# A change to a kernel

A Trainium2 kernel in raw Bass for eight cores. Each change is traced through the code before it is run; then its result is given, and at the end why.

## The inputs

From the reference program:

~~~python
D_MODEL = 1024
BATCH = 8
SEQ = 2048
DEPTH = 2
HEAD_DIM = 64
CONV_CH = D_MODEL // 4
LRU_WIDTH = D_MODEL // 4
LRU_HEADS = LRU_WIDTH // HEAD_DIM
ATT_WIDTH = D_MODEL // 2
ATT_HEADS = ATT_WIDTH // HEAD_DIM
D_MIX = CONV_CH + LRU_WIDTH + ATT_WIDTH
D_IN_PROJ = 2 * CONV_CH + 2 * LRU_WIDTH + 3 * ATT_WIDTH
IN_SPLITS = (CONV_CH, 2 * CONV_CH, 2 * CONV_CH + LRU_WIDTH, 2 * CONV_CH + 2 * LRU_WIDTH,
             2 * CONV_CH + 2 * LRU_WIDTH + ATT_WIDTH, 2 * CONV_CH + 2 * LRU_WIDTH + 2 * ATT_WIDTH)
CONV_KERNEL = 31
LRU_CONV_KERNEL = 4
LRU_C = 8.0
DILATED_PATTERNS = ((128, 1), (512, 4), (2048, 16))
ROPE_THETA = 10000.0
N_MEM = 256
MEM_HEADS = 4
MEM_HEAD_DIM = D_MODEL // MEM_HEADS
D_FF = 2816
FFN_CONV_KERNEL = 3
EPS = 1e-6
def setup_inputs(seed: int = 0) -> dict:
    key = jax.random.key(seed)
    ks = iter(jax.random.split(key, 40))
    L = DEPTH
    f32 = jnp.float32
    def nrm(shape, fan_in):
        return jax.random.normal(next(ks), shape, f32) * (fan_in ** -0.5)
    def gain(shape):
        return 1.0 + 0.05 * jax.random.normal(next(ks), shape, f32)
    def bias(shape):
        return 0.02 * jax.random.normal(next(ks), shape, f32)
    x = jax.random.normal(next(ks), (BATCH, SEQ, D_MODEL), f32)
    mem = jax.random.normal(next(ks), (BATCH, N_MEM, D_MODEL), f32)
    u = jax.random.uniform(next(ks), (L, LRU_WIDTH), f32, 0.9, 0.999)
    a0 = u ** (1.0 / LRU_C)
    lru_lambda = jnp.log(a0) - jnp.log1p(-a0)
    blk = LRU_WIDTH // LRU_HEADS
    return {
        "x": x,
        "mem": mem,
        "g_mix_pre": gain((L, D_MODEL)),
        "w_in": nrm((L, D_MODEL, D_IN_PROJ), D_MODEL),
        "conv_w": nrm((L, CONV_KERNEL, CONV_CH), CONV_KERNEL),
        "conv_b": bias((L, CONV_CH)),
        "conv_ln_g": gain((L, CONV_CH)),
        "conv_ln_b": bias((L, CONV_CH)),
        "lru_conv_w": nrm((L, LRU_CONV_KERNEL, LRU_WIDTH), LRU_CONV_KERNEL),
        "lru_conv_b": bias((L, LRU_WIDTH)),
        "lru_w_a": nrm((L, LRU_HEADS, blk, blk), blk),
        "lru_b_a": bias((L, LRU_WIDTH)),
        "lru_w_i": nrm((L, LRU_HEADS, blk, blk), blk),
        "lru_b_i": bias((L, LRU_WIDTH)),
        "lru_lambda": lru_lambda,
        "w_out": nrm((L, D_MIX, D_MODEL), D_MIX),
        "g_mix_post": gain((L, D_MODEL)),
        "g_mem_pre": gain((L, D_MODEL)),
        "g_mem_kv": gain((L, D_MODEL)),
        "w_mem_q": nrm((L, D_MODEL, D_MODEL), D_MODEL),
        "w_mem_kv": nrm((L, D_MODEL, 2 * D_MODEL), D_MODEL),
        "w_mem_o": nrm((L, D_MODEL, D_MODEL), D_MODEL),
        "g_mem_post": gain((L, D_MODEL)),
        "g_ffn_pre": gain((L, D_MODEL)),
        "w_up": nrm((L, D_MODEL, 2 * D_FF), D_MODEL),
        "ffn_conv_w": nrm((L, FFN_CONV_KERNEL, 2 * D_FF), FFN_CONV_KERNEL),
        "ffn_conv_b": bias((L, 2 * D_FF)),
        "w_down": nrm((L, D_FF, D_MODEL), D_FF),
        "g_ffn_post": gain((L, D_MODEL)),
    }
~~~

## The kernel

This version passes the check below. Parts that the changes do not touch are left out, as marked.

~~~python
import contextlib
import numpy as np
import concourse.bass as bass
import concourse.mybir as mybir
from concourse.bass_utils import run_bass_kernel_spmd
F32 = mybir.dt.float32
BF16 = mybir.dt.bfloat16
AF = mybir.ActivationFunctionType
ALU = mybir.AluOpType
S = 2048
D = 1024
NL = 2
TB = 512
NTB = 4
NMEM = 256
DFF = 2816
NGC = 22
HT = 1024
# ... lines 19 to 21 left out
PC = {}
# ... lines 23 to 29 left out
NPAR = -(-_o // 8) * 8
# ... lines 31 to 36 left out
def tbs(tb):
    return slice(tb * TB, (tb + 1) * TB)
def hts(h):
    return slice(h * HT, (h + 1) * HT)
# ... lines 41 to 48 left out
    def hit(self, sem, *events, by=1):
        self.count[sem] += by
        for e in events:
            self.spot[e] = (sem, self.count[sem])
        return self.handles[sem], by
    def due(self, engine, *events):
        args = []
        for e in events:
            if self.past is None:
                continue
            sem, value = self.past.spot[e]
            if self.seen.get((engine, sem), 0) < value:
                self.seen[(engine, sem)] = value
                args.append((self.handles[sem], value))
        return args
# ... lines 64 to 89 left out
class Weave:
    def __init__(self):
        self.sides = []
    def add(self, side, delay=0, every=1):
# ... lines 94 to 120 left out
        self.index = {w: n for n, w in enumerate(self.order)}
# ... lines 122 to 124 left out
def program(nc, bk, wts, dr, sb, psum):
    ps = [psum[:, b * TB:(b + 1) * TB] for b in range(8)]
    XH, HH, PAR, MSK, MEAN, IDENT, CST = (sb[n] for n in ("XH", "HH", "PAR", "MSK", "MEAN", "IDENT", "CST"))
    SQY, SQX, RS, WS = (sb[n] for n in ("SQY", "SQX", "RS", "WS"))
    WV, VS, GW, CSN, RT, QT, KT, VR, PP, P2, OS, R2, CA = (
        sb[n] for n in ("WV", "VS", "GW", "CSN", "RT", "QT", "KT", "VR", "PP", "P2", "OS", "R2", "CA"))
    UPB, STG, X4, TAPS, EYE, SGT, AC, BG, BX = (sb[n] for n in ("UPB", "STG", "X4", "TAPS", "EYE", "SGT", "AC", "BG", "BX"))
    UBS, US, T1S, T2S, T3S = (sb[n] for n in ("UBS", "US", "T1S", "T2S", "T3S"))
    SQ = SQY.rearrange("p a t -> p (a t)").rearrange("p (a t) -> p a t", a=4)
    MT, MN, KM, VM, AM, BM, PM, DN, WK, WQ, WO = (sb[n] for n in ("MT", "MN", "KM", "VM", "AM", "BM", "PM", "DN", "WK", "WQ", "WO"))
    G, WD, GT, UU, YFX, FIX = (sb[n] for n in ("G", "WD", "GT", "UU", "YFX", "FIX"))
    YFH = [HH[h].rearrange("p c t -> p (c t)").bitcast(F32).rearrange("p (c t) -> p c t", c=4) for h in range(2)]
    EPSAP, ONEAP = CST[:, 0:1], CST[:, 1:2]
    def par(l, name, i=0):
        c = PC[name] + i
        return PAR[:, l, c:c + 1]
    def pair(b):
        return psum[:, b * TB:b * TB + HT]
    def yf(h, c):
        return YFH[h][:, c, :] if c < 4 else YFX[h][:, c - 4, :]
    def mixed(kc):
        return CA[:, kc, :] if kc < 2 else (BG[:, kc - 2, :] if kc < 4 else QT[:, kc - 4, :])
    def yt(h, c):
        return YFH[h][:, c, :] if c < 4 else YFX[0][:, c - 4, :]
    def pe_stat_y(pe, nm):
        tile = ("norm", nm)
        b, emptied = bk.open_tile(tile, 2, hold=True)
        for c in range(8):
            for w in bk.due("pe", ("consts",), ("sq", nm, c), *(emptied if c == 0 else [])):
                pe.wait_ge(*w)
            for tq in range(2):
                mm = pe.matmul(ps[b + tq], MEAN, SQY[:, bk.slot("sqy", (nm, c)), tbs(tq)], start=c == 0, stop=c == 7)
            mm.then_inc(*bk.hit("full", ("sq_used", nm, c), *([("full", tile)] if c == 7 else [])))
# ... lines 158 to 167 left out
                    *bk.hit("full", ("sq_used", nm, c, tq), *([("full", tile)] if c == 7 and tq == 1 else [])))
            yield
        bk.close_tile(tile)
    def act_root(act, nm, width=HT):
# ... lines 172 to 176 left out
        act.activation(out=RS[:, slot, 0:width], in_=psum[:, b * TB:b * TB + width], func=AF.Ln, bias=EPSAP, scale=1.0).then_inc(
# ... lines 178 to 180 left out
        act.activation(out=RS[:, slot, 0:width], in_=RS[:, slot, 0:width], func=AF.Exp, scale=-0.5).then_inc(
# ... lines 182 to 185 left out
    def act_pre(act, nm):
        l, kind, h = nm
# ... lines 188 to 207 left out
    def x_made(nm, c):
        l, kind, h = nm
# ... lines 210 to 212 left out
    def h_free(nm):
        l, kind, h = nm
        return [("full", ("cs", l, h, 3, 1))] if kind == "ffn_pre" else []
    def dve_pre(dve, nm):
        l, kind, h = nm
# ... lines 218 to 224 left out
    def dve_post(dve, nm, src):
        l, kind, h = nm
        def scale(c):
# ... lines 228 to 247 left out
    def by(side, n):
# ... lines 249 to 254 left out
        for kc in range(8):
# ... lines 256 to 258 left out
        mm.then_inc(*bk.hit("full", ("full", tile), *([("w_used", w)] if used else [])))
    def pe_half(pe, tile, w, rhs, events):
        b, emptied = bk.open_tile(tile, 2)
        s = wts.slot(w)
        for tq in range(2):
            for kc in range(8):
                for x in bk.due("pe", *((("w", w), *emptied) if kc + tq == 0 else ()), *events(kc)):
                    pe.wait_ge(*x)
                mm = pe.matmul(ps[b + tq], WS[:, s, kc, :], rhs(kc, tq), start=kc == 0, stop=kc == 7)
        mm.then_inc(*bk.hit("full", ("full", tile), ("w_used", w)))
# ... lines 269 to 275 left out
    def pool_feed(pool, last):
        while wts.asked <= min(last, len(wts.order) - 1):
# ... lines 278 to 281 left out
            pool.dma_start(out=WS[:, n % 4, :, :], in_=w_source(w)).then_inc(*bk.hit("ws%d" % (n % 4), ("w", w), by=16))
            wts.asked += 1
    def h_rhs(tb):
        return lambda kc: HH[tb // 2][:, kc, tbs(tb % 2)]
    def h_events(l, kind, tb):
        return lambda kc: [("h", l, kind, kc, tb // 2)]
    def pe_proj_out(pe, weave, l, wname, kind, h, src):
        for oc in range(8):
            pe_half(pe, ("y", l, kind, h, oc), (wname, l, h, oc), lambda kc, tq: src(kc)[:, tbs(2 * h + tq)], lambda kc: [])
            weave.tick()
    def act_y(act, l, kind, h, oc, dst, before):
        tile = ("y", l, kind, h, oc)
        nm = (l, kind, h)
        slot, prev = bk.take("sqy", 2, (nm, oc))
        for w in bk.due("act", ("full", tile), *[("sq_used", *key) for key in prev]):
            act.wait_ge(*w)
        act.activation(out=SQY[:, slot, :], in_=pair(bk.bank(tile)), func=AF.Square).then_inc(*bk.hit("sq", ("sq", nm, oc)))
        for w in bk.due("act", *before):
            act.wait_ge(*w)
        act.copy(out=dst(h, oc), in_=pair(bk.bank(tile))).then_inc(*bk.hit("y", tile, ("emptied", tile)))
    def act_proj_out(act, weave, l, kind, h, free):
        for oc in range(8):
            act_y(act, l, kind, h, oc, yt, free(oc))
            weave.tick()
# ... lines 306 to 311 left out
        for i, (g, tq) in enumerate(GROUPS):
# ... lines 313 to 324 left out
        for ch in range(2):
# ... lines 326 to 332 left out
        for name, ch, w in some:
# ... lines 334 to 340 left out
        for kc in range(8):
# ... lines 342 to 344 left out
        mm.then_inc(*bk.hit("full", ("full", tile)))
    def act_project(act, weave, l, h):
# ... lines 347 to 375 left out
        for ch in range(2):
            for tq in range(2):
                tb = 2 * h + tq
                tile = ("a_gate", l, ch, tb)
                before = [("glu", l, *glu_at(4 * h + 2 * ch + tq - 2))] if 4 * h + 2 * ch + tq >= 2 else []
# ... lines 381 to 387 left out
        for tq in range(2):
# ... lines 389 to 394 left out
        for tq in range(2):
# ... lines 396 to 413 left out
        for i, (g, tq) in enumerate(GROUPS):
# ... lines 415 to 430 left out
        for ch in range(2):
            for tq in range(2):
                tb = 2 * h + tq
                tile = ("a_val", l, ch, tb)
# ... lines 435 to 463 left out
        for ch in range(2):
# ... lines 465 to 475 left out
        tb = 2 * h + tq
# ... lines 477 to 513 left out
    def sp_project(sp, l, h):
        for tq in range(2):
# ... lines 516 to 518 left out
            else:
                before = [("y_used", l - 1, "ffn_post", 0, 7)] if l else []
# ... lines 521 to 533 left out
        for i, (g, tq) in enumerate(GROUPS):
# ... lines 535 to 549 left out
        sp.dma_start(out=dr["xd"][h, c], in_=XH[h][:, c, :]).then_inc(*bk.hit("xst%d" % h, ("x_stored", l, h), by=16))
    PAIR_UNITS = [(2, g, 0) for g in range(4)] + [(pat, m, i) for m in range(4) for pat in range(2) for i in range(2)]
    UNITS = [(p,) + u for p in range(4) for u in PAIR_UNITS]
    NU = len(UNITS)
# ... lines 554 to 567 left out
        return sum(len(range(S)[queries]) for _, queries in unit_parts(u))
# ... lines 569 to 601 left out
        mm.then_inc(*bk.hit("full", ("full", tile)))
    def v_block(p, pat, n, hh):
        return VR[:, bk.slot("vr", (p, pat)), n, rows(hh)]
    def pe_values(pe, l, t):
# ... lines 606 to 629 left out
        src, _ = p_tile(l, u)
        parts = values_of(u)
        c = 0
        for j, (n, cols) in enumerate(parts):
            nq = len(range(TB)[cols])
            c += nq
            for hh in range(2):
                pe.matmul(ps[4][rows(hh), cols], v_block(p, pat, n, hh), src[:, hh, c - nq:c], start=False,
                          stop=t in LAST and j == len(parts) - 1)
            for hh in range(2):
                mm = pe.matmul(ps[5][rows(hh), cols], ones, src[:, hh, c - nq:c], start=False, stop=t in LAST and j == len(parts) - 1)
        mm.then_inc(*bk.hit("full", ("pv_done", l, u), *([("full", tile), ("full", sums)] if t in LAST else []),
                            *([("v_used", l, p, pat)] if m == 3 and i == 1 else [])))
    def pe_beside(pe, l, t):
        for tb in range(NTB):
# ... lines 645 to 658 stand in the diff
                pe_values(pe, l, t - LAG)
            pe_beside(pe, l, t)
    def pe_conv(pe, l, tb, ch, part):
        tile = ("conv", l, ch, tb)
        n = 2 * tb + ch
        if part == 0:
            b, emptied = bk.open_tile(tile, at=6 + ch)
            for w in bk.due("pe", *emptied, ("diag", l, ch), ("x4", l, n)):
# ... lines 667 to 671 left out
            mm.then_inc(*bk.hit("full", ("full", tile)))
# ... lines 673 to 677 left out
        for ch in range(2):
            mm = pe.matmul(ps[7], MEAN, SQ[:, 2 * (kind == "norm") + ch, :], start=ch == 0, stop=ch == 1)
        mm.then_inc(*bk.hit("full", ("full", tile)))
    def it_at(it):
        return it % 2, it // 2
    def pe_gates(pe, l, it):
        ch, hf = it_at(it)
        for a in range(2):
# ... lines 686 to 691 left out
            mm.then_inc(*bk.hit("full", ("full", tile), *([("lru_full", l, it)] if a else [])))
    def pe_gate(pe, l, it, n):
        ch, hf = it_at(it)
        a, tq = n // 2, n % 2
        tile = ("lru", l, it, n)
        b, emptied = bk.open_tile(tile, at=6)
        for w in bk.due("pe", *emptied, ("gw", l), ("ub", l, it)):
            pe.wait_ge(*w)
# ... lines 700 to 706 stand in the diff
                tile = ("score", l, t)
                dst, before = p_tile(l, u)
                for w in bk.due("act", ("full", tile), *before):
                    act.wait_ge(*w)
                act.activation(out=dst[:, :, 0:wd], in_=pair(bk.bank(tile)).rearrange("p (a t) -> p a t", a=2)[:, :, 0:wd], func=AF.Exp,
                               scale=0.125).then_inc(*bk.hit("pexp", ("pexp", l, t), ("emptied", tile)))
# ... lines 713 to 715 left out
    def act_den(act, l, p, m):
# ... lines 717 to 720 left out
        act.activation(out=R2[:, n % 2, :], in_=ps[5], func=AF.Ln, scale=float(D)).then_inc(*bk.hit("rinv", ("r_ln", l, p, m), ("emptied", tile)))
        for w in bk.due("act", ("r_ln", l, p, m)):
            act.wait_ge(*w)
        act.activation(out=R2[:, n % 2, :], in_=R2[:, n % 2, :], func=AF.Exp, scale=-1.0).then_inc(*bk.hit("rinv", ("rinv", l, p, m)))
    def act_beside(act, l, t):
        for tb in range(NTB):
            k = t - PERIOD * tb
# ... lines 728 to 775 stand in the diff
    def act_lambda(act, l):
        for w in bk.due("act", ("par",), ("consts",)):
            act.wait_ge(*w)
        act.activation(out=CST[:, 4:6], in_=PAR[:, l, PC["lru_lambda"]:PC["lru_lambda"] + 2], func=AF.Exp, scale=-1.0).then_inc(
            *bk.hit("lam", ("lam_e", l)))
        for w in bk.due("act", ("lam_e", l)):
            act.wait_ge(*w)
        act.activation(out=CST[:, 4:6], in_=CST[:, 4:6], func=AF.Ln, bias=ONEAP, scale=1.0).then_inc(*bk.hit("lam", ("lam_l", l)))
    def act_gates(act, l, it):
        ch, hf = it_at(it)
        for a in range(2):
# ... lines 787 to 789 left out
            act.activation(out=(T1S, T3S)[a][hf], in_=pair(bk.bank(tile)), func=AF.Exp, bias=CST[:, 8 + 2 * a + ch:9 + 2 * a + ch], scale=-1.0).then_inc(
# ... lines 791 to 795 left out
    def act_gate(act, l, it, n):
        ch, hf = it_at(it)
        a, tq = n // 2, n % 2
        tile = ("lru", l, it, n)
        for w in bk.due("act", ("full", tile), ("lam", l), *([("lru_out", l, 2)] if it == 3 else stored(l, 1))):
            act.wait_ge(*w)
        act.activation(out=(T1S, T3S)[a][hf][:, tbs(tq)], in_=ps[6], func=AF.Exp, bias=CST[:, 8 + 2 * a + ch:9 + 2 * a + ch], scale=-1.0).then_inc(
            *bk.hit("gate", ("gate_e", l, it, a), ("emptied", tile)))
    def act_gate_ln(act, l, it, a):
        t = (T1S, T3S)[a][it // 2]
        for w in bk.due("act", ("gate_e", l, it, a)):
            act.wait_ge(*w)
        act.activation(out=t, in_=t, func=AF.Ln, bias=ONEAP, scale=1.0).then_inc(*bk.hit("gate", ("gate_l", l, it, a)))
    def act_gate_exp(act, l, it):
        t = T1S[it // 2]
        for w in bk.due("act", ("gate_l", l, it, 0)):
            act.wait_ge(*w)
        act.activation(out=t, in_=t, func=AF.Exp, scale=-1.0).then_inc(*bk.hit("gate", ("gate", l, it)))
    def act_decay(act, l, it):
        ch, hf = it_at(it)
        for w in bk.due("act", ("gate", l, it)):
            act.wait_ge(*w)
        act.activation(out=T2S[hf], in_=T1S[hf], func=AF.Exp, scale=CST[:, 4 + ch:5 + ch]).then_inc(*bk.hit("decay", ("decay", l, it)))
    def act_beta(act, l, it):
        t = T1S[it // 2]
        for w in bk.due("act", ("a2", l, it)):
            act.wait_ge(*w)
        act.activation(out=t, in_=t, func=AF.Ln, bias=ONEAP, scale=-1.0).then_inc(*bk.hit("beta", ("b_ln", l, it)))
    def act_share(act, l, it):
        t = T3S[it // 2]
        for w in bk.due("act", ("share_ln", l, it)):
            act.wait_ge(*w)
        act.activation(out=t, in_=t, func=AF.Exp).then_inc(*bk.hit("beta", ("share", l, it)))
    def pool_ub(pool, l, it):
        before = [("lru_full", l, it - 1)] if it % 2 else [("full", ("norm", (l - 1, "ffn_post", 1)))] if it == 0 and l else []
        for w in bk.due("pool", ("u", l, it, 3), *before):
            pool.wait_ge(*w)
        pool.tensor_copy(out=UBS[it // 2], in_=US[it // 2]).then_inc(*bk.hit("ub", ("ub", l, it)))
    def pool_a2(pool, l, it):
        hf = it // 2
        for w in bk.due("pool", ("decay", l, it)):
# ... lines 837 to 853 stand in the diff
                        for w in bk.due("pool", ("centred", l, ch, tb), *([("full", ("norm", l, tb - 1))] if tb else [("lru_full", l, 1)])):
                            pool.wait_ge(*w)
# ... lines 856 to 862 stand in the diff
                p, m = LAST[t - LAG]
                n = 4 * p + m
                tile = ("o", l, p, m)
                for w in bk.due("dve", ("full", tile), *([("attn", l, (n - 2) // 4, (n - 2) % 4)] if n >= 2 else [("lru_out", l, 1)])):
# ... lines 867 to 869 left out
            if t - LAG - 1 in LAST:
# ... lines 871 to 874 left out
                dve.tensor_tensor(out=QT[:, p, tbs(m)], in0=OS[:, n % 2, :], in1=R2[:, n % 2, :], op=ALU.mult).then_inc(
# ... lines 876 to 885 left out
    def dve_lambda(dve, l):
# ... lines 887 to 891 left out
        dve.tensor_scalar(out=CST[:, 4:6], in0=CST[:, 4:6], scalar1=-8.0, scalar2=None, op0=ALU.mult, op1=ALU.bypass).then_inc(
            *bk.hit("lamv", ("lam", l)))
    def dve_beside(dve, l, t):
        for tb in range(NTB):
            k = t - PERIOD * tb
            if k == 19:
                for ch in range(2):
                    for w in bk.due("dve", ("full", ("mean", l, tb)), ("conv", l, ch, tb), ("mean_in", l, ch, tb)):
# ... lines 900 to 928 stand in the diff
        src = BX[:, ch, 1 + j + HT * hf:1 + j + HT * hf + HT]
        if j == 0:
            if it % 2:
                before = [("ub", l, it - 1), ("biu", l, it - 1)]
            elif hf:
                before = [*stored(l, 1), *moved(l, 1)]
            else:
                before = [("y_used", l - 1, "ffn_post", 1, 7)] if l else []
            for w in bk.due("dve", ("bpad", l), *[("bx", l, ch, tb) for tb in range(2 * hf + 2)], *before):
                dve.wait_ge(*w)
            dve.tensor_scalar(out=u, in0=src, scalar1=par(l, "lru_conv_w", 4 * ch), scalar2=par(l, "lru_conv_b", ch),
                              op0=ALU.mult, op1=ALU.add).then_inc(*bk.hit("u", ("u", l, it, 0)))
        else:
            for w in bk.due("dve", ("u", l, it, j - 1)):
                dve.wait_ge(*w)
            dve.scalar_tensor_tensor(out=u, in0=src, scalar=par(l, "lru_conv_w", 4 * ch + j), in1=u, op0=ALU.mult, op1=ALU.add).then_inc(
                *bk.hit("u", ("u", l, it, j)))
    def dve_recur(dve, l, it, n):
        ch, hf = it_at(it)
        u, t1, t2, t3 = US[hf], T1S[hf], T2S[hf], T3S[hf]
        carry = CST[:, 16 + ch:17 + ch]
        if n == 0:
            for w in bk.due("dve", ("b_ln", l, it), ("gate_l", l, it, 1)):
                dve.wait_ge(*w)
            dve.scalar_tensor_tensor(out=t3, in0=t1, scalar=0.5, in1=t3, op0=ALU.mult, op1=ALU.subtract).then_inc(*bk.hit("lru", ("share_ln", l, it)))
        elif n == 1:
            for w in bk.due("dve", ("share", l, it), ("u", l, it, 3)):
                dve.wait_ge(*w)
            dve.tensor_tensor(out=t3, in0=t3, in1=u, op=ALU.mult).then_inc(*bk.hit("lru", ("biu", l, it)))
        elif n == 2:
            for w in bk.due("dve", ("biu", l, it), ("decay", l, it), *([("carry", l, it - 2)] if hf else [])):
                dve.wait_ge(*w)
            dve.tensor_tensor_scan(out=t1, data0=t2, data1=t3, initial=carry if hf else 0.0, op0=ALU.mult, op1=ALU.add).then_inc(
                *bk.hit("lru", ("scan", l, it)))
        else:
            for w in bk.due("dve", ("scan", l, it), *[("bg", l, ch, 2 * hf + tq) for tq in range(2)]):
                dve.wait_ge(*w)
            if hf == 0:
# ... lines 967 to 986 stand in the diff
        for w in bk.due("sp", ("upad", l), *[("glu", l, ch, i) for i in range(tb + 1)], ("h", l, "mix_pre", 7, 1), *stored(l, 1), *before):
            sp.wait_ge(*w)
        for c in range(4):
            for i in range(4):
                at = 2 + i + TB * tb
                wd = TB + 28 - (i == 3)
                sp.dma_start(out=X4[32 * i:32 * i + 32, n % 3, c, 0:wd], in_=UPB[32 * c:32 * c + 32, ch, at:at + wd]).then_inc(
                    *bk.hit("xf%d" % (n % 3), ("x4", l, n), by=16))
    def sp_values(sp, l, n):
        p, pat = n // 3, (2, 0, 1)[n % 3]
        slot, prev = bk.take("vr", 5, (p, pat)) if l == 0 else (bk.slot("vr", (p, pat)), [((n - 5) // 3, (2, 0, 1)[(n - 5) % 3])] if n >= 5 else [])
        before = [("v_used", l, *key) for key in prev]
        if n == 0:
            before += [("v_out", l, blk) for blk in range(14, 16)] + [("full", ("a_val", l, 1, 1))]
        if n == 2:
            before += [("full", ("a_val", l, 1, 3))]
        for w in bk.due("sp", *before):
            sp.wait_ge(*w)
        src = dr["vd"][p]
        if pat == 0:
            src = src.rearrange("(j k) c -> k j c", k=128)
        elif pat == 1:
            src = src.rearrange("(m k r) c -> k m r c", m=4, k=128)
        else:
            src = src.rearrange("(k r) c -> k r c", k=128)
        dst = VR[:, slot, :, :]
        sp.dma_start(out=dst.rearrange("p (m r) c -> p m r c", m=4) if pat == 1 else dst, in_=src).then_inc(
            *bk.hit("vr%d" % slot, ("v_in", l, p, pat), by=16))
# ... lines 1015 to 1032 left out
    def pe_kv(pe, l, name, i):
        tile = (name, l, i)
        b, emptied = bk.open_tile(tile)
        for o in range(2):
            oc = 2 * i + o
# ... lines 1038 to 1041 left out
        mm.then_inc(*bk.hit("full", ("full", tile)))
# ... lines 1043 to 1051 left out
        mm.then_inc(*bk.hit("full", ("full", tile), *([("w_used", ("mq", l, j)) for j in (2 * hd, 2 * hd + 1)] if d else [])))
# ... lines 1053 to 1061 left out
        mm.then_inc(*bk.hit("full", ("full", tile), *([("w_used", ("mo", l, j)) for j in (2 * hd, 2 * hd + 1)] if kt else [])))
# ... lines 1063 to 1072 left out
            mm.then_inc(*bk.hit("full", ("full", tile)))
# ... lines 1074 to 1082 left out
        mm.then_inc(*bk.hit("full", ("full", tile)))
# ... lines 1084 to 1088 left out
    def pe_y_part(pe, l, h, oc, kcs, b, emptied):
        for tq in range(2):
# ... lines 1091 to 1094 left out
        if kcs[-1] == 7:
            mm.then_inc(*bk.hit("full", ("full", ("y", l, "mem_post", h, oc))))
    def pe_y(pe, weave, l, h):
# ... lines 1098 to 1103 left out
        for oc in range(2):
# ... lines 1105 to 1117 left out
        for oc in range(3, 8):
            pe_y_part(pe, l, h, oc, range(8), *bk.open_tile(("y", l, "mem_post", h, oc), 2))
            weave.tick()
    def act_kv_norm(act, l):
        nm = (l, "kv", 0)
        for c in range(8):
            slot, prev = bk.take("sqx", 4, (nm, c))
            for w in bk.due("act", ("memx", l), *[("sq_used", *key) for key in prev]):
                act.wait_ge(*w)
# ... lines 1127 to 1132 stand in the diff
        tile = (name, l, i)
        for w in bk.due("act", ("full", tile)):
            act.wait_ge(*w)
        act.copy(out=(KM if name == "km" else VM)[:, 2 * i:2 * i + 2, :].rearrange("p a t -> p (a t)"), in_=ps[bk.bank(tile)]).then_inc(
            *bk.hit(name, (name, l, i), ("emptied", tile)))
    def act_a(act, l, hd, d):
# ... lines 1139 to 1141 left out
        act.copy(out=AM[:, 4 * d:4 * d + 4, NMEM * hd:NMEM * hd + NMEM], in_=pair(bk.bank(tile)).rearrange("p (a t) -> p a t", a=4)).then_inc(
            *bk.hit("am", ("am", l, hd, d), ("emptied", tile)))
    def act_b_mem(act, l, kc):
# ... lines 1145 to 1147 left out
        act.copy(out=BM[:, kc, :], in_=pair(bk.bank(tile))).then_inc(*bk.hit("bm", ("bm", l, kc), ("emptied", tile)))
    def act_s(act, weave, l, h):
        for hd in range(4):
            for kt in range(2):
# ... lines 1152 to 1154 left out
                act.activation(out=PM[:, 2 * hd + kt, :], in_=pair(bk.bank(tile)), func=AF.Exp, scale=1.0 / 16.0).then_inc(
# ... lines 1156 to 1159 left out
    def act_den_mem(act, l, h, hd):
# ... lines 1161 to 1164 left out
        act.activation(out=DN[:, n % 2, :], in_=pair(bk.bank(tile)), func=AF.Ln, scale=float(D)).then_inc(
# ... lines 1166 to 1168 left out
        act.activation(out=DN[:, n % 2, :], in_=DN[:, n % 2, :], func=AF.Exp, scale=-1.0).then_inc(*bk.hit("den", ("den", l, h, hd)))
    def dve_kv_norm(dve, l):
        nm = (l, "kv", 0)
        for c in range(8):
            for w in bk.due("dve", ("rs", nm), ("memx", l)):
                dve.wait_ge(*w)
            dve.scalar_tensor_tensor(out=MN[:, c, :], in0=MT[:, c, :], scalar=par(l, "g_mem_kv", c), in1=RS[:, bk.slot("rs", nm), 0:NMEM],
                                     op0=ALU.mult, op1=ALU.mult).then_inc(*bk.hit("memn", ("memn", l, c), *([("rs_used", nm)] if c == 7 else [])))
# ... lines 1177 to 1182 left out
    def pool_wk(pool, l, name, i, *before):
        for w in bk.due("pool", *before):
            pool.wait_ge(*w)
        oc = 2 * i + 8 * (name == "vm")
# ... lines 1187 to 1209 left out
    DOWN = [(0, 0), (1, 0), (0, 1), (1, 1)] + [(oc, part) for oc in range(2, 8) for part in range(2)]
# ... lines 1211 to 1214 left out
        for gc, which in UP:
# ... lines 1216 to 1220 left out
        for n, (oc, part) in enumerate(DOWN):
# ... lines 1222 to 1231 left out
            mm.then_inc(*bk.hit("full", ("wd_used", l, n), *([("full", tile)] if part else [])))
            if part:
                weave.tick()
    def act_up(act, weave, l, h):
        for gc, which in UP:
# ... lines 1237 to 1245 left out
            if h:
                for w in bk.due("act", ("fix", l)):
                    act.wait_ge(*w)
                for t in range(2):
                    act.activation(out=out[:, t:t + 1], in_=psum[:, b * TB + t:b * TB + t + 1], func=AF.Identity, bias=FIX[:, cc, t:t + 1],
                                   scale=par(l, "ffn_conv_w", 3 * cc + 2))
            act.activation(out=out[:, 2 * h:HT], in_=psum[:, b * TB + 2 * h:b * TB + HT], func=AF.Identity, bias=par(l, "ffn_conv_b", cc),
                           scale=par(l, "ffn_conv_w", 3 * cc + 2)).then_inc(*bk.hit("ug", ("ug", tile)))
# ... lines 1254 to 1262 left out
        for oc in range(8):
# ... lines 1264 to 1270 left out
        for gc, which in UP:
# ... lines 1272 to 1285 left out
    def dve_fix(dve, l):
        c0 = PC["ffn_conv_w"]
        w0, w1 = PAR[:, l, c0:c0 + 132:3], PAR[:, l, c0 + 1:c0 + 132:3]
        bias = PAR[:, l, PC["ffn_conv_b"]:PC["ffn_conv_b"] + 44]
# ... lines 1290 to 1302 left out
    def pool_wd(pool, l, n):
        oc, part = DOWN[n % len(DOWN)]
        if n == 0:
            before = [("full", ("y", l, "mem_post", 1, 7))]
        else:
            before = [("wd_used", l, n - 3)] if n >= 3 else []
# ... lines 1309 to 1312 left out
    def pool_product(pool, l, h, gc):
        before = []
        if gc == 0:
            before = [("full", ("y", l, "ffn_post", 0, 7))] if h else []
# ... lines 1317 to 1333 left out
    with nc.Block() as block:
# ... lines 1335 to 1384 left out
        def _(act):
            weave = Weave()
            for l in range(NL):
                for h in range(2):
                    act_project(act, weave, l, h)
                act_mix(act, l)
                weave.add(act_kv_norm(act, l), 3)
                act_proj_out(act, weave, l, "mix_post", 0, lambda c: [])
# ... lines 1393 to 1399 stand in the diff
                    weave.tick()
                weave.finish()
                for hd in range(4):
                    for d in range(2):
                        act_a(act, l, hd, d)
                weave.add(act_pre(act, (l, "mem_pre", 1)), 1)
# ... lines 1406 to 1483 left out
        def _(sp):
# ... lines 1485 to 1495 left out
            for h in range(2):
                for c in range(8):
                    for w in bk.due("sp", ("x", (NL - 1, "ffn_post", h), c)):
                        sp.wait_ge(*w)
                    sp.dma_start(out=dr["outT"][c * 128:(c + 1) * 128, hts(h)], in_=XH[h][:, c, :]).then_inc(*bk.hit("out", ("out",), by=16))
            sp.wait_ge(bk.handles["out"], 16 * 16)
def sbuf_map(nc):
    base = -(-nc.sbuf_base // 64) * 64
    t = {}
    def put(name, shape, dtype, offset):
        n = int(np.prod(shape[1:])) * (4 if dtype == F32 else 2)
        t[name] = nc.alloc_sbuf_tensor_at(name, shape, dtype, offset=offset)[:]
        return offset + n
# ... lines 1509 to 1534 left out
    o = xb
    for name in ("U", "T1", "T2", "T3"):
        o = put(name + "b", [128, HT], F32, o)
    o = put("X4", [128, 3, 4, TB + 28], BF16, o)
# ... lines 1539 to 1545 stand in the diff
    o = put("QT", [128, 4, S], BF16, o)
    o = put("KT", [128, 4, S], BF16, o)
    put("PP", [128, 4, 2, TB], BF16, o)
    o = put("CSN", [128, 2, 2, TB], F32, o)
# ... lines 1550 to 1554 left out
    p = o
    for name in ("U", "T1", "T2", "T3"):
        p = put(name + "a", [128, HT], F32, p)
    for name in ("UB", "U", "T1", "T2", "T3"):
# ... lines 1559 to 1565 stand in the diff
    o = put("PM", [128, 8, HT], BF16, z)
    o = put("AM", [128, 8, 4 * NMEM], BF16, o)
    o = put("MN", [128, 8, NMEM], BF16, o)
    o = put("KM", [128, 8, NMEM], BF16, o)
    o = put("VM", [128, 8, NMEM], BF16, o)
    put("WO", [128, 4, 8, 128], BF16, o)
    o += 4 * HT * 4
# ... lines 1573 to 1579 stand in the diff
    put("YFX1", [128, 4, HT], F32, o)
    o = put("GT", [128, 2, HT], F32, o)
    o = put("UU", [128, 2, HT], F32, o)
    o = put("FIX", [128, 2 * NGC, 3], F32, o)
    t["YFX"] = [t["YFX0"], t["YFX1"]]
    return t
def build_once(past):
    nc = bass.Bass("TRN2", target_bir_lowering=False)
    dr = {}
    for name, shape in (("xT", [D, S]), ("memT", [D, NMEM]), ("par", [NL, 128, NPAR]), ("w_in", [NL, W_IN_EXT // 128, 128, 8, 128]),
# ... lines 1590 to 1593 left out
        dr[name] = nc.dram_tensor(name, shape, F32, kind="ExternalInput").ap()
    dr["vd"] = nc.dram_tensor("vd", [4, S, 128], BF16).ap()
    dr["xd"] = nc.dram_tensor("xd", [2, 8, 128, HT], F32).ap()
    dr["outT"] = nc.dram_tensor("outT", [D, S], F32, kind="ExternalOutput").ap()
# ... lines 1598 to 1601 left out
        bk = Book(handles, past)
# ... lines 1603 to 1622 left out
def _prep_shared(inp):
# ... lines 1624 to 1633 left out
    par = np.zeros((NL, 128, NPAR), np.float32)
# ... lines 1635 to 1652 left out
    for ch in range(2):
# ... lines 1654 to 1661 left out
        "par": par, "w_in": tile_w(w_in_ext), "gw": gw, "w_out": tile_w(f(inp["w_out"])), "w_mq": np.ascontiguousarray(f(inp["w_mem_q"]).transpose(0, 2, 1)).reshape(NL, 8, 128, 8, 128),
# ... lines 1663 to 1680 left out
~~~

## The check

Each version is built for the chip and then run in the instruction-level simulator with its race detector on. The run must end, and the outputs must be finite and agree with the reference within bounds. A version can fail by a data race, a semaphore race, a deadlock, NaN or inf, wrong values, a read of memory that it has not written, or a refusal by the build. The simulator fills memory that was never written with NaN and refuses most reads of bytes that still belong to an earlier tile.

## Change 1, to the kernel above

~~~diff
--- before.py
+++ after.py
@@ -645,14 +645,14 @@
             k = t - PERIOD * tb
             if 0 <= k < 16:
                 pe_conv(pe, l, tb, k // 8, k % 8)
-            if tb % 2 == 0 and 10 <= k < 14:
-                pe_gate(pe, l, 2 + tb // 2, k - 10)
+            if tb % 2 == 0 and 10 <= k - 2 * tb < 14:
+                pe_gate(pe, l, 2 + tb // 2, k - 2 * tb - 10)
             if k == 18:
                 pe_ln(pe, l, tb, "mean")
             if k == 22:
                 pe_ln(pe, l, tb, "norm")
     def pe_mix(pe, l):
-        for t in range(NU + 6):
+        for t in range(NU + 8):
             if t < NU:
                 pe_scores(pe, l, t)
             if LAG <= t < NU + LAG:
@@ -700,7 +700,7 @@
         pe.matmul(ps[6], GW[:, 2 * a + ch, :], UBS[hf][:, tbs(tq)], start=True, stop=True).then_inc(
             *bk.hit("full", ("full", tile), *([("lru_full", l, it)] if n == 3 else [])))
     def act_mix(act, l):
-        for t in range(NU + 6):
+        for t in range(NU + 8):
             if t < NU:
                 u = UNITS[t]
                 wd = unit_width(u)
@@ -728,48 +728,60 @@
             if k in (8, 16):
                 act_conv(act, l, tb, k // 8 - 1)
             if k == 23:
+                act_ln_log(act, l, tb)
+            if k == 24:
                 act_ln_root(act, l, tb)
-            if k in (25, 26):
-                act_silu(act, l, tb, k - 25)
+            if k in (26, 27):
+                act_silu_e(act, l, tb, k - 26)
+            if k in (28, 29):
+                act_silu_log(act, l, tb, k - 28)
+            if k in (30, 31):
+                act_silu(act, l, tb, k - 30)
             it = 2 + tb // 2
-            if tb % 2 == 0 and 10 <= k < 14:
-                act_gate(act, l, it, k - 10)
-            if tb % 2 == 0 and k == 14:
-                act_gate_ln(act, l, it, 0)
-            if tb % 2 == 0 and k == 15:
-                act_gate_exp(act, l, it)
-            if tb % 2 == 0 and k == 17:
-                act_decay(act, l, it)
-            if tb % 2 == 0 and k == 18:
-                act_gate_ln(act, l, it, 1)
-            if tb % 2 == 0 and k == 19:
-                act_beta(act, l, it)
-            if tb % 2 == 0 and k == 21:
-                act_share(act, l, it)
+            if tb % 2 == 0:
+                k -= 2 * tb
+                if 10 <= k < 14:
+                    act_gate(act, l, it, k - 10)
+                if k == 14:
+                    act_gate_ln(act, l, it, 0)
+                if k == 15:
+                    act_gate_exp(act, l, it)
+                if k == 16:
+                    act_decay(act, l, it)
+                if k == 17:
+                    act_gate_ln(act, l, it, 1)
+                if k == 18:
+                    act_beta(act, l, it)
+                if k == 21:
+                    act_share(act, l, it)
     def act_conv(act, l, tb, ch):
         tile = ("conv", l, ch, tb)
         for w in bk.due("act", ("full", tile), *([("cat", l, ch, tb - 2)] if tb >= 2 else [("lru_out", l, 1)] if tb else [])):
             act.wait_ge(*w)
         act.activation(out=AC[tb % 2][:, ch, :], in_=ps[6 + ch], func=AF.Identity, bias=par(l, "conv_b", ch), scale=1.0).then_inc(
             *bk.hit("conv", ("conv", l, ch, tb), ("emptied", tile)))
-    def act_ln_root(act, l, tb):
+    def act_ln_log(act, l, tb):
         tile = ("norm", l, tb)
         for w in bk.due("act", ("full", tile), *([("scaled", l, 1, tb - 2)] if tb >= 2 else [])):
             act.wait_ge(*w)
         act.activation(out=RS[:, tb % 2, 0:TB], in_=ps[7], func=AF.Ln, bias=EPSAP, scale=D / 256.0).then_inc(
             *bk.hit("rs", ("ln_ln", l, tb), ("emptied", tile)))
+    def act_ln_root(act, l, tb):
         for w in bk.due("act", ("ln_ln", l, tb)):
             act.wait_ge(*w)
         act.activation(out=RS[:, tb % 2, 0:TB], in_=RS[:, tb % 2, 0:TB], func=AF.Exp, scale=-0.5).then_inc(*bk.hit("rs", ("ln_rs", l, tb)))
+    def act_silu_e(act, l, tb, ch):
+        for w in bk.due("act", ("scaled", l, ch, tb), ("lam", l), *([("cat", l, ch, tb - 1)] if tb else [])):
+            act.wait_ge(*w)
+        act.activation(out=RS[:, ch, TB:HT], in_=AC[tb % 2][:, ch, :], func=AF.Exp, bias=CST[:, 14 + ch:15 + ch], scale=CST[:, 12 + ch:13 + ch]).then_inc(
+            *bk.hit("silu", ("silu_e", l, ch, tb)))
+    def act_silu_log(act, l, tb, ch):
+        e = RS[:, ch, TB:HT]
+        for w in bk.due("act", ("silu_e", l, ch, tb)):
+            act.wait_ge(*w)
+        act.activation(out=e, in_=e, func=AF.Ln, bias=ONEAP, scale=1.0).then_inc(*bk.hit("silu", ("silu_l", l, ch, tb)))
     def act_silu(act, l, tb, ch):
         e = RS[:, ch, TB:HT]
-        for w in bk.due("act", ("scaled", l, ch, tb), ("lam", l), *([("cat", l, ch, tb - 1)] if tb else [])):
-            act.wait_ge(*w)
-        act.activation(out=e, in_=AC[tb % 2][:, ch, :], func=AF.Exp, bias=CST[:, 14 + ch:15 + ch], scale=CST[:, 12 + ch:13 + ch]).then_inc(
-            *bk.hit("silu", ("silu_e", l, ch, tb)))
-        for w in bk.due("act", ("silu_e", l, ch, tb)):
-            act.wait_ge(*w)
-        act.activation(out=e, in_=e, func=AF.Ln, bias=ONEAP, scale=1.0).then_inc(*bk.hit("silu", ("silu_l", l, ch, tb)))
         for w in bk.due("act", ("silu_l", l, ch, tb)):
             act.wait_ge(*w)
         act.activation(out=e, in_=e, func=AF.Exp, scale=-1.0).then_inc(*bk.hit("silu", ("silu", l, ch, tb)))
@@ -837,17 +849,17 @@
             pool.wait_ge(*w)
         pool.tensor_tensor(out=T1S[hf], in0=T2S[hf], in1=T2S[hf], op=ALU.mult).then_inc(*bk.hit("a2", ("a2", l, it)))
     def pool_mix(pool, l):
-        for t in range(NU + 6):
+        for t in range(NU + 8):
             for tb in range(NTB):
                 k = t - PERIOD * tb
-                if k == 5 and tb % 2 == 0:
+                if k == 5 + 2 * tb and tb % 2 == 0:
                     pool_ub(pool, l, 2 + tb // 2)
                 if k in (9, 17):
                     ch = k // 8 - 1
                     for w in bk.due("pool", ("conv", l, ch, tb), *([("full", ("mean", l, tb - 1))] if tb else [])):
                         pool.wait_ge(*w)
                     pool.tensor_copy(out=SQ[:, ch, :], in_=AC[tb % 2][:, ch, :]).then_inc(*bk.hit("sqp", ("mean_in", l, ch, tb)))
-                if k == 18 and tb % 2 == 0:
+                if k == 17 + 2 * tb and tb % 2 == 0:
                     pool_a2(pool, l, 2 + tb // 2)
                 if k == 20:
                     for ch in range(2):
@@ -856,7 +868,7 @@
                         a = AC[tb % 2][:, ch, :]
                         pool.tensor_tensor(out=SQ[:, 2 + ch, :], in0=a, in1=a, op=ALU.mult).then_inc(*bk.hit("sqp", ("norm_in", l, ch, tb)))
     def dve_mix(dve, l):
-        for t in range(NU + 6):
+        for t in range(NU + 8):
             if 1 <= t <= NU:
                 dve_mask(dve, l, t - 1)
             if t - LAG in LAST:
@@ -900,29 +912,30 @@
                         dve.wait_ge(*w)
                     dve.scalar_tensor_tensor(out=AC[tb % 2][:, ch, :], in0=ps[7], scalar=-D / 256.0, in1=AC[tb % 2][:, ch, :], op0=ALU.mult,
                                              op1=ALU.add).then_inc(*bk.hit("ln", ("centred", l, ch, tb), *([("emptied", ("mean", l, tb))] if ch else [])))
-            if k == 24:
-                for ch in range(2):
-                    for w in bk.due("dve", ("ln_rs", l, tb), ("centred", l, ch, tb)):
-                        dve.wait_ge(*w)
-                    dve.tensor_tensor(out=AC[tb % 2][:, ch, :], in0=AC[tb % 2][:, ch, :], in1=RS[:, tb % 2, 0:TB], op=ALU.mult).then_inc(
-                        *bk.hit("ln", ("scaled", l, ch, tb)))
-            if k == 27:
-                for ch in range(2):
-                    for w in bk.due("dve", ("silu", l, ch, tb), ("scaled", l, ch, tb)):
-                        dve.wait_ge(*w)
-                    dve.tensor_scalar(out=AC[tb % 2][:, ch, :], in0=AC[tb % 2][:, ch, :], scalar1=par(l, "conv_ln_g", ch),
-                                      scalar2=par(l, "conv_ln_b", ch), op0=ALU.mult, op1=ALU.add).then_inc(*bk.hit("ln", ("z", l, ch, tb)))
-                for ch in range(2):
-                    for w in bk.due("dve", ("z", l, ch, tb)):
-                        dve.wait_ge(*w)
-                    dve.tensor_tensor(out=CA[:, ch, tbs(tb)], in0=AC[tb % 2][:, ch, :], in1=RS[:, ch, TB:HT], op=ALU.mult).then_inc(
-                        *bk.hit("ln", ("cat", l, ch, tb)))
-            if tb % 2 == 0 and k in (20, 22, 23, 25):
-                dve_recur(dve, l, 2 + tb // 2, (20, 22, 23, 25).index(k))
+            if k in (25, 26):
+                ch = k - 25
+                for w in bk.due("dve", ("ln_rs", l, tb), ("centred", l, ch, tb)):
+                    dve.wait_ge(*w)
+                dve.tensor_tensor(out=AC[tb % 2][:, ch, :], in0=AC[tb % 2][:, ch, :], in1=RS[:, tb % 2, 0:TB], op=ALU.mult).then_inc(
+                    *bk.hit("ln", ("scaled", l, ch, tb)))
+            if k in (29, 30):
+                ch = k - 29
+                for w in bk.due("dve", ("silu_e", l, ch, tb), ("scaled", l, ch, tb)):
+                    dve.wait_ge(*w)
+                dve.tensor_scalar(out=AC[tb % 2][:, ch, :], in0=AC[tb % 2][:, ch, :], scalar1=par(l, "conv_ln_g", ch),
+                                  scalar2=par(l, "conv_ln_b", ch), op0=ALU.mult, op1=ALU.add).then_inc(*bk.hit("ln", ("z", l, ch, tb)))
+            if k in (31, 32):
+                ch = k - 31
+                for w in bk.due("dve", ("z", l, ch, tb), ("silu", l, ch, tb)):
+                    dve.wait_ge(*w)
+                dve.tensor_tensor(out=CA[:, ch, tbs(tb)], in0=AC[tb % 2][:, ch, :], in1=RS[:, ch, TB:HT], op=ALU.mult).then_inc(
+                    *bk.hit("ln", ("cat", l, ch, tb)))
+            if tb % 2 == 0 and k - 2 * tb in (20, 22, 23, 25):
+                dve_recur(dve, l, 2 + tb // 2, (20, 22, 23, 25).index(k - 2 * tb))
         for tb in range(NTB):
             k = t - PERIOD * tb
-            if tb % 2 == 0 and 0 <= k < 4:
-                dve_tap(dve, l, 2 + tb // 2, k)
+            if tb % 2 == 0 and 0 <= k - 2 * tb < 4:
+                dve_tap(dve, l, 2 + tb // 2, k - 2 * tb)
     def dve_tap(dve, l, it, j):
         ch, hf = it_at(it)
         u = US[hf]
@@ -967,20 +980,21 @@
                 dve.tensor_copy(out=carry, in_=t1[:, HT - 1:HT]).then_inc(*bk.hit("lru", ("carry", l, it)))
             dve.tensor_tensor(out=BG[:, ch, hts(hf)], in0=t1, in1=BG[:, ch, hts(hf)], op=ALU.mult).then_inc(*bk.hit("lru", ("lru_out", l, it)))
     def sp_mix(sp, l):
-        for what, n in ([("v", n) for n in range(5)] + [("x4", 3), ("x4", 4), ("v", 5), ("v", 6), ("v", 7),
-                        ("x4", 5), ("x4", 6), ("v", 8), ("v", 9), ("v", 10), ("x4", 7), ("v", 11)]):
-            (sp_values if what == "v" else sp_taps)(sp, l, n)
-        done = [[("full", ("conv", l, 1, 3)), ("u", l, 3, 3), ("lru_full", l, 3), ("cat", l, 1, 2)], [("lru_out", l, 3)]]
-        for h in range(2):
-            for w in bk.due("sp", *done[h]):
-                sp.wait_ge(*w)
-            for c in range(8):
-                sp.dma_start(out=XH[h][:, c, :], in_=dr["xd"][h, c] if l else dr["xT"][c * 128:(c + 1) * 128, hts(h)]).then_inc(
-                    *bk.hit("xre%d" % h, ("x_back", l, h), by=16))
-        for w in bk.due("sp", ("attn", l, 3, 3), ("cat", l, 1, 3)):
+        for n in range(3):
+            sp_values(sp, l, n)
+        for w in bk.due("sp", ("full", ("a_val", l, 1, 3))):
             sp.wait_ge(*w)
         for c in range(8):
             sp.dma_start(out=MT[:, c, :], in_=dr["memT"][c * 128:(c + 1) * 128, :]).then_inc(*bk.hit("memx", ("memx", l), by=16))
+        for what, n in ([("v", n) for n in range(3, 5)] + [("x4", 3), ("x4", 4), ("v", 5), ("v", 6), ("v", 7),
+                        ("x4", 5), ("x4", 6), ("v", 8), ("v", 9), ("v", 10), ("x4", 7), ("v", 11)]):
+            (sp_values if what == "v" else sp_taps)(sp, l, n)
+        for h, c, before in ([(0, c, [("u", l, 3, 3), *[("x4", l, n) for n in (5, 6, 7)]]) for c in range(6)] + [(0, 6, [("cat", l, 1, 2)])] + [(1, c, [("lru_out", l, 3)]) for c in range(4)]
+                             + [(0, 7, [("full", ("conv", l, 1, 3))])] + [(1, c, [("full", ("conv", l, 1, 3))]) for c in range(4, 8)]):
+            for w in bk.due("sp", *before):
+                sp.wait_ge(*w)
+            sp.dma_start(out=XH[h][:, c, :], in_=dr["xd"][h, c] if l else dr["xT"][c * 128:(c + 1) * 128, hts(h)]).then_inc(
+                *bk.hit("xre%d" % h, ("x_back", l, h), by=16))
     def sp_taps(sp, l, n):
         tb, ch = n // 2, n % 2
         before = [("full", ("conv", l, ch_, tb_)) for tb_, ch_ in [((n - 3) // 2, (n - 3) % 2)] if n >= 3]
@@ -1127,6 +1141,8 @@
             act.activation(out=SQX[:, slot, 0:NMEM], in_=MT[:, c, :], func=AF.Square).then_inc(*bk.hit("sq", ("sq", nm, c)))
             if c % 2:
                 yield
+        for w in bk.due("act", *[("cat", l, ch, 3) for ch in range(2)]):
+            act.wait_ge(*w)
         act_root(act, nm, NMEM)
         yield
     def act_kv(act, l, name, i):
@@ -1393,7 +1409,7 @@
                 weave.finish()
                 act_root(act, (l, "mix_post", 0))
                 weave.add(act_pre(act, (l, "mem_pre", 0)), 2)
-                act_proj_out(act, weave, l, "mix_post", 1, lambda c: [("y_used", l, "mix_post", 0, c)] if c >= 4 else [])
+                act_proj_out(act, weave, l, "mix_post", 1, lambda c: [("y_used", l, "mix_post", 0, c)] if c >= 4 else [("memn", l, 7)])
                 weave.add(act_root_side(act, (l, "mix_post", 1)))
                 for i in range(4):
                     act_kv(act, l, "km", i)
@@ -1539,7 +1555,8 @@
     put("TAPS0", [128, 4, 8, 32], BF16, o)
     t["TAPS"] = [t["TAPS0"], t["TAPS1"]]
     o = put("VR", [128, 5, 16, 128], BF16, ha)
-    put("UBb", [128, HT], BF16, o)
+    o = put("UBb", [128, HT], BF16, o)
+    put("MT", [128, 8, NMEM], F32, o)
     put("WV", [128, 8, TB], BF16, z)
     o = put("CA", [128, 2, S], BF16, z)
     o = put("BG", [128, 2, S], BF16, o)
@@ -1559,7 +1576,7 @@
         t[name + "S"] = [t[name + "a"], t[name + "b"]]
     o = put("OS", [128, 2, TB], F32, o)
     o = put("R2", [128, 2, TB], F32, o)
-    o = put("AC1", [128, 2, TB], F32, o)
+    o = put("AC1", [128, 2, TB], F32, o + 2 * TB * 4)
     put("EYE", [128, 32], BF16, z + 86272)
     t["AC"] = [t["AC0"], t["AC1"]]
     put("WQ", [128, 4, 8, 128], BF16, z)
@@ -1573,7 +1590,6 @@
     put("WK", [128, 8, 8, 128], BF16, o)
     o = put("BM", [128, 8, D], BF16, o)
     put("DN", [128, 2, HT], F32, o)
-    put("MT", [128, 8, NMEM], F32, o)
     o = put("G", [128, NGC, HT], BF16, z)
     o = put("YFX0", [128, 4, HT], F32, o)
     o = put("WD", [128, 3, NGC // 2, 128], BF16, o)
~~~

### Trace

1. The hunks, in order.
 - PE: for tb=2 the gate matmuls (bank 6) run 4 ticks later, at k=14..17. All four mix loops grow from NU+6 to NU+8.
 - ACT: the LN root splits into log (k=23) and exp (k=24). Silu splits into e (26,27), log (28,29) and exp (30,31), on RS and sems "rs" and "silu". The gate chain uses k-2*tb, with decay, ln and beta one tick earlier.
 - Pool: `pool_ub` moves to k=5+2*tb and `pool_a2` to k=17+2*tb.
 - DVE: scaled moves to 25,26, z to 29,30 and cat to 31,32; z waits on silu_e and cat on silu. Recur and taps shift by 2*tb.
 - SP: MT loads early; XH reloads chunk by chunk under separate waits (sems xre0, xre1).
 - ACT kv norm waits on cat 3 before its root. `mix_post` half 1 waits on memn 7 for c<4.
 - Map: MT moves behind UBb in `ha`; AC1 moves up 4096 bytes.

2. Loop length. `UNITS` has 4*(4+16)=80 entries, so t now reaches 87. The last DVE action is cat, tb=3, k=32, at t=3*PERIOD+32. PERIOD is in a line left out. PERIOD 18 gives 86, which fits; 19 would give 89 and cat would never be emitted. The line is unseen, so no fault rests on it.

3. Does the delayed gate collide in bank 6 with conv ch 0? For tb=2 the gate sits at k=14..17. Conv ch 0 of tb=2 is emptied by `act_conv` at k=8, and conv ch 0 of tb=3 opens at k=PERIOD. With 18 the last gate tile precedes it by a tick, and `open_tile(tile, at=6)` hands the gate's ("emptied", tile) to the next opener. Bank 7 keeps its order: conv ch 1 until k=16, mean 18, norm 22 emptied at 23, next ch 1 at 26.

4. Gate chain for it=3 (tb=2, k'=k-4). The taps run at k'=0..3. `pool_ub` at k=9 is k'=5 and needs ("u", l, 3, 3). Gates run at 10..13, ln at 14, exp at 15, decay at 16. `pool_a2` at k=21 is k'=17 and waits on decay, which also ends ACT's read of T1. Beta at 18 waits on a2. Recur n=0 at 20 waits on b_ln and gate_l; share runs at 21; recur 22, 23, 25 follow. Every producer sits at an earlier tick, or in the same tick without a return edge, so no cycle forms. Overwriting it=2's T1, T2 and T3 is held by `("lru_out", l, 2)` in `act_gate`.

5. Silu. Scaled ch 0/1 run at 25/26, silu_e at 26/27 waiting on scaled. z overwrites AC in place; may ACT still be reading it? The z wait lists ("silu_e", l, ch, tb), and the increment rides on that activation, so the read has ended. silu_log waits on silu_e, silu on silu_l, and cat on both z and silu. The next block's silu_e overwrites RS[:, ch, TB:HT] only after ("cat", l, ch, tb-1). Increments of "silu" all come from ACT, whose queue the Trainium skill calls strict FIFO, so the interleaved order of channels keeps each threshold meaningful.

6. ln_log writes RS[:, tb%2, 0:TB] after ("scaled", l, 1, tb-2), and DVE issues ch 1 last. ln_rs waits on ln_ln even though both are on ACT. The split lost no wait.

7. The MT address. VR takes 5*16*128*2=20480 bytes and UBb 2048, so MT lies at 22528..30720 from `ha`. If HH[0] and HH[1] of 16384 bytes each stand there, MT is inside HH[1]. The DMA waits on ("full", ("a_val", l, 1, 3)), the condition `sp_values` already uses for HH[1]; VR slots and UBb end below it. Who overwrites MT? `yt(1, c)` for c<4 is YFH[1]. The added `[("memn", l, 7)]` makes ACT wait until the last DVE read; ACT's own squares came before the rs on which memn depends. `yt(0, c)` for c<4 touches HH[0] only.

8. Can memn 7 deadlock? ACT's kv root is woven into `mix_post` 0 and finished before half 1. DVE must issue `dve_kv_norm` before it waits for anything from half 1; that order is in lines left out.

9. The removed wait on attn(3,3) and cat(1,3) before memx: what leaned on it? Old MT shared bytes with AC1; it no longer does. RS[:, ch, TB:HT] is overwritten by the full-width `act_root` calls after the kv one, and the new cat wait for ch 0 and 1 closes that. MN lies on KT at z+32768. DVE writes it, and DVE has already waited on ("full", ("o", l, 3, 3)), which comes after PE's scores. This is ordered without memx.

10. YFX0 spans z+45056..61440, written by ACT at half 0, c>=4, before the new cat wait. Does it meet OS or R2, which DVE may still read? EYE at z+86272 stands near the end of the four "a" tiles, which start where OS starts: OS would be at about 69,000 and R2 at about 73,000. That is an inference, but it puts OS beyond YFX0. KT and PP below are PE operands, and PE runs the projection after its mix.

11. AC1 thereby moves from T2a's bytes to T3a's. The first write, tb=1, waits on ("lru_out", l, 1), after it=1's scan read T3a. It ends before EYE's start. DN reuses it much later, after ACT has waited on cat 3.

12. XH reloads. XH[1] chunks 0..3 are Ub, T1b, T2b, T3b of 4096 bytes each, and `("lru_out", l, 3)` ends their use, ub(3) included by the chain. Chunks 4..7 hold X4 (12960 bytes) and following tiles; the conv(1,3) wait covers PE's reads. XH[0] chunks 0..5 wait on u(3,3) and x4 5, 6, 7. Do x4 0..4 still read UPB? n%3 gives xf2, xf0, xf1, and the cumulative values cover all earlier ones; since every increment is awaited in full, the DMA page's warning about partial counts is met. Chunk 6 waits on cat(1,2), and chunk 7 comes later on the same queue after lru_out 3, which implies the dropped lru_full 3. The exact XH[0] layout is left out.

13. The ("x_back", l, h) event takes its last count. For h=0 that is (0,7) and for h=1 (1,7), so consumers wait for all eight DMAs. Nothing the mix needs follows these waits on SP.

14. Weighing: no printed line shows a fault. What remains is PERIOD, DVE's order around `dve_kv_norm`, and unseen waits that leaned on memx. The riskiest new access is MT inside HH[1], closed by the a_val wait before the load and the memn 7 wait before `yt(1, c)`. The forecast is a pass.

Verdict before the run: it passes the check (chance of passing: 77 in 100).

### Result

The version failed with a data race.

~~~text
RaceCondition: Single-core race (core 0)
READ(CA_73) without proper synchronization with prior op WRITE(CA_73) which is DVE instruction #319, but this READ is only synchronized with DVE instructions through #316.
Prior Instruction I-18032 : DVE TensorTensor out=[dt.bfloat16@CA_73_set+1536:[[4096, 128], [1, 512]]] in=[dt.float32@AC1_90_set:[[1024, 128], [1, 512]], dt.float32@RS_54_set+512:[[2048, 128], [1, 512]]] op=AluOpType.mult  update:S[s_ln]++1
Current Instruction I-3586 :  PE Matmult out=[dt.float32@psum_set+512:[[4096, 128], [1, 512]]] in=[dt.bfloat16@CA_73_set+1536:[[4096, 128], [1, 512]], dt.bfloat16@WS_55_set:[[4096, 128], [1, 128]]] start_tensor_calc=True stop_tensor_calc=False tile_size=(128, 128) tile_position=(0, 0) 
~~~

## Trying a fix

The matmul reads `CA` from element 1536, which is channel 0 of block 3, with `start_tensor_calc=True`: half 1 of `mix_post`, kc=0, tq=1. The write is DVE #319, `("cat", l, 0, 3)`; PE is ordered only through #316. `pe_proj_out` passes `lambda kc: []`, so `pe_half` waits only for weights and an emptied bank. Formerly SP waited on `("cat", l, 1, 3)` before `memx`, ACT's kv squares waited on `memx`, and PE likely waited on those squares. The change loads `MT` early and drops that wait. ACT's new cat wait stands after the squares, so neither they nor the banks emptied earlier carry it. PE needs its own wait on the last cat of its half. `pe_proj_out` is the reading place; in half 1 DVE order then covers `BG` and `QT` too.

~~~diff
--- before.py
+++ after.py
@@ -288,5 +288,5 @@
     def pe_proj_out(pe, weave, l, wname, kind, h, src):
         for oc in range(8):
-            pe_half(pe, ("y", l, kind, h, oc), (wname, l, h, oc), lambda kc, tq: src(kc)[:, tbs(2 * h + tq)], lambda kc: [])
+            pe_half(pe, ("y", l, kind, h, oc), (wname, l, h, oc), lambda kc, tq: src(kc)[:, tbs(2 * h + tq)], lambda kc: [("cat", l, 1, 2 * h + 1)])
             weave.tick()
     def act_y(act, l, kind, h, oc, dst, before):
~~~

Channel 1 of block 3 is DVE's last cat, so its count covers #319 and every earlier mix write. It depends on ACT's silu work, which precedes the projection, so no cycle should form; `due` drops repeats. No space or increment changes. The remaining risk is another reader or overwriter in left-out lines that leaned on the old `memx` wait, such as the loads into `WK`, whose bytes likely meet `OS` and `R2`. Chance of passing: 77 in 100.

The patched version passed the check.

The run confirms that PE's wait on `("cat", l, 1, 2 * h + 1)` closes the race, and the check reported no second one; the patched version was not run on a chip. It cures the fault and keeps all of change 1. It asks for more order than the first matmul needs: kc=0, tq=0 reads only channel 0 of block 2, yet in half 1 it also waits for block 3. The remark on `WK` against `OS` and `R2` guessed at left-out lines, and the run reported nothing there.

## Why change 1 failed

The rule is from the Trainium skill's architecture overview: engines run in parallel, and only semaphores order one engine's read after another's write. Before the change, these matmuls had no wait of their own on the mix results. They were protected through SP's wait before `memx`, ACT's squares of `MT` and then, likely, PE's statistics on those squares or the banks that ACT emptied after them. The lines that hold this last link to PE are left out, so it is inferred; the missing wait in `pe_proj_out` is printed.

A chip could read stale `CA`; whether timing would hide it was not run.

The trace in hindsight. Step 9 went wrong. It asked of the removed wait "what leaned on it?" but checked only reused bytes: AC1, RS and MN. It did not ask which reader took its data order from that wait. It weighed the new `cat` wait in `act_kv_norm` for RS alone and did not mention `CA`; that line holds ACT only, after its squares have been issued.

The printed code showed the gap: `pe_proj_out` ends in `lambda kc: []`, while `mixed` reads `CA`, `BG` and `QT`, all written by other engines in the mix. Step 10's "PE runs the projection after its mix" is true of PE's own queue and says nothing about DVE's last `cat`.

Step 14 therefore named the wrong riskiest access, MT inside HH[1], and missed the printed fault. Step 5 checked what `cat` waits for and that the next block's `silu_e` waits for `cat`, but not whether PE, which reads `CA`, does. The patched version adds the missing wait at that reader.

To carry over. When a wait on one queue is removed or moved, list each engine that inherited order through it, and check every read and every overwrite that carries no wait of its own, here the reads by the matmuls of `pe_proj_out`. A replacement wait on another engine protects a reader only if that reader waits for something that comes after it.
